# A change to a kernel

A Trainium2 kernel in Tile. Each change is traced through the code before it is run; then its result is given, and at the end why.

## The reference

~~~python
import jax, jax.numpy as jnp
from jax import lax
import numpy as np
D_MODEL = 1024
BATCH = 1
SEQ = 1024
DEPTH = 1
D_MIX = D_MODEL
D_A = D_MIX // 2
D_B = D_MIX - D_A
N_HEADS_A = 8
HEAD_DIM_A = D_A // N_HEADS_A
N_GROUPS_B = 8
GROUP_DIM_B = D_B // N_GROUPS_B
CHUNK = 128
CONV_WIDTH = 31
D_IN = 2 * D_A + 2 * D_B
D_FF = -(-8 * D_MODEL // (3 * 256)) * 256
N_MOD = 6
EPS = 1e-6
kernel_name = "hybrid_sgu_conformer_conv_adaln_block"
def rmsnorm(x, g):
    xf = x.astype(jnp.float32)
    y = xf * lax.rsqrt(jnp.mean(xf * xf, axis=-1, keepdims=True) + EPS)
    return (y * g.astype(jnp.float32)).astype(x.dtype)
def layernorm(x, g, b):
    xf = x.astype(jnp.float32)
    mu = jnp.mean(xf, axis=-1, keepdims=True)
    xc = xf - mu
    var = jnp.mean(xc * xc, axis=-1, keepdims=True)
    y = xc * lax.rsqrt(var + EPS) * g.astype(jnp.float32) + b.astype(jnp.float32)
    return y.astype(x.dtype)
def modulate(h, shift, scale):
    return h * (1 + scale[:, None, :]) + shift[:, None, :]
def spatial_gating_mixer(u, v, ln_g, ln_b, w_s, b_s):
    B, S, _ = v.shape
    v = layernorm(v, ln_g, ln_b)
    v = v.reshape(B, S // CHUNK, CHUNK, N_HEADS_A, HEAD_DIM_A)
    causal = jnp.tril(jnp.ones((CHUNK, CHUNK), dtype=bool))
    w = jnp.where(causal[None], w_s, jnp.zeros_like(w_s)).astype(v.dtype)
    mixed = jnp.einsum('hts,bcshd->bcthd', w, v) + b_s.T.astype(v.dtype)[None, None, :, :, None]
    return u * mixed.reshape(B, S, D_A)
def conformer_conv_mixer(val, gate, conv_w, conv_b, gn_g, gn_b):
    B, S, _ = val.shape
    y = val * jax.nn.sigmoid(gate)
    y = lax.conv_general_dilated(
        y, conv_w[:, None, :].astype(y.dtype), window_strides=(1,),
        padding=[(CONV_WIDTH - 1, 0)],
        dimension_numbers=('NWC', 'WIO', 'NWC'),
        feature_group_count=D_B) + conv_b.astype(y.dtype)
    y = y.reshape(B, S, N_GROUPS_B, GROUP_DIM_B)
    y = layernorm(y, gn_g.reshape(N_GROUPS_B, GROUP_DIM_B), gn_b.reshape(N_GROUPS_B, GROUP_DIM_B))
    return jax.nn.silu(y.reshape(B, S, D_B))
def setup_inputs(seed: int = 0) -> dict:
    key = jax.random.key(seed)
    ks = jax.random.split(key, 24)
    f32 = jnp.float32
    nrm = lambda k, shape, s: jax.random.normal(k, shape, f32) * s
    L = DEPTH
    return {
        "x": jax.random.normal(ks[0], (BATCH, SEQ, D_MODEL), f32),
        "c": jax.random.normal(ks[1], (BATCH, D_MODEL), f32),
        "ada_w": nrm(ks[2], (L, D_MODEL, N_MOD * D_MODEL), D_MODEL ** -0.5),
        "ada_b": nrm(ks[3], (L, N_MOD * D_MODEL), 0.02),
        "norm1_g": 1.0 + nrm(ks[4], (L, D_MODEL), 0.05),
        "w_in": nrm(ks[5], (L, D_MODEL, D_IN), D_MODEL ** -0.5),
        "b_in": nrm(ks[6], (L, D_IN), 0.02),
        "a_ln_g": 1.0 + nrm(ks[7], (L, D_A), 0.05),
        "a_ln_b": nrm(ks[8], (L, D_A), 0.02),
        "a_spatial_w": nrm(ks[9], (L, N_HEADS_A, CHUNK, CHUNK), CHUNK ** -0.5),
        "a_spatial_b": 1.0 + nrm(ks[10], (L, N_HEADS_A, CHUNK), 0.1),
        "b_conv_w": nrm(ks[11], (L, CONV_WIDTH, D_B), CONV_WIDTH ** -0.5),
        "b_conv_b": nrm(ks[12], (L, D_B), 0.02),
        "b_gn_g": 1.0 + nrm(ks[13], (L, D_B), 0.05),
        "b_gn_b": nrm(ks[14], (L, D_B), 0.02),
        "out_norm_a_g": 1.0 + nrm(ks[15], (L, D_A), 0.05),
        "out_norm_b_g": 1.0 + nrm(ks[16], (L, D_B), 0.05),
        "w_out": nrm(ks[17], (L, D_MIX, D_MODEL), D_MIX ** -0.5),
        "norm2_g": 1.0 + nrm(ks[18], (L, D_MODEL), 0.05),
        "w_ffn_in": nrm(ks[19], (L, D_MODEL, 2 * D_FF), D_MODEL ** -0.5),
        "w_ffn_out": nrm(ks[20], (L, D_FF, D_MODEL), D_FF ** -0.5),
        "ada_f_w": nrm(ks[21], (D_MODEL, 2 * D_MODEL), D_MODEL ** -0.5),
        "ada_f_b": nrm(ks[22], (2 * D_MODEL,), 0.02),
        "norm_f_g": 1.0 + nrm(ks[23], (D_MODEL,), 0.05),
    }
def reference(x, c, ada_w, ada_b, norm1_g, w_in, b_in, a_ln_g, a_ln_b, a_spatial_w,
              a_spatial_b, b_conv_w, b_conv_b, b_gn_g, b_gn_b, out_norm_a_g, out_norm_b_g,
              w_out, norm2_g, w_ffn_in, w_ffn_out, ada_f_w, ada_f_b, norm_f_g):
    c_act = jax.nn.silu(c)
    for i in range(DEPTH):
        cond = c_act @ ada_w[i] + ada_b[i]
        shift1, scale1, gate1, shift2, scale2, gate2 = jnp.split(cond, N_MOD, axis=-1)
        h = modulate(rmsnorm(x, norm1_g[i]), shift1, scale1)
        z = h @ w_in[i] + b_in[i]
        u, v, val, gate = jnp.split(z, [D_A, 2 * D_A, 2 * D_A + D_B], axis=-1)
        y_a = spatial_gating_mixer(jax.nn.gelu(u, approximate=False),
                                   jax.nn.gelu(v, approximate=False),
                                   a_ln_g[i], a_ln_b[i], a_spatial_w[i], a_spatial_b[i])
        y_b = conformer_conv_mixer(val, gate, b_conv_w[i], b_conv_b[i], b_gn_g[i], b_gn_b[i])
        y = jnp.concatenate([rmsnorm(y_a, out_norm_a_g[i]), rmsnorm(y_b, out_norm_b_g[i])], axis=-1)
        x = x + gate1[:, None, :] * (y @ w_out[i])
        h2 = modulate(rmsnorm(x, norm2_g[i]), shift2, scale2)
        g_ff, up_ff = jnp.split(h2 @ w_ffn_in[i], 2, axis=-1)
        x = x + gate2[:, None, :] * ((jax.nn.silu(g_ff) * up_ff) @ w_ffn_out[i])
    shift_f, scale_f = jnp.split(c_act @ ada_f_w + ada_f_b, 2, axis=-1)
    return modulate(rmsnorm(x, norm_f_g), shift_f, scale_f)
_drawn_inputs = setup_inputs
def setup_inputs(seed=0):
    import zlib
    import numpy as np
    out = dict(_drawn_inputs(seed))
    spreads = {}
    factors = {'b_in': 6.08,
     'a_ln_g': 5.605,
     'a_ln_b': 31.421,
     'b_conv_b': 6.118,
     'b_gn_g': 2.796,
     'b_gn_b': 8.0,
     'out_norm_a_g': 3.285,
     'out_norm_b_g': 3.325,
     'a_spatial_b': 3.05,
     'norm2_g': 4.228,
     'ada_f_b': 2.718}
    for name, (base, spread) in spreads.items():
        noise = np.random.default_rng([zlib.crc32(name.encode()), seed]).standard_normal(out[name].shape)
        drawn = base * np.exp(spread * noise) if base else spread * noise
        out[name] = __import__('jax').numpy.asarray(drawn.astype(out[name].dtype))
    for name, factor in factors.items():
        out[name] = (out[name] * factor).astype(out[name].dtype)
    return out
~~~

## The kernel

This version passes the check below. Parts that the changes do not touch are left out, as marked.

~~~python
from contextlib import ExitStack, contextmanager, nullcontext
import concourse.bass as bass
import concourse.tile as tile
from concourse import mybir
from concourse._compat import with_exitstack
F32 = mybir.dt.float32
F32R = mybir.dt.float32r
BF16 = mybir.dt.bfloat16
AF = mybir.ActivationFunctionType
ALU = mybir.AluOpType
P = 128
S = 1024
D = 1024
KD = D // P
H = 512
# ... lines 16 to 22 left out
ROUNDS = (4, 4, 3)
N_ACT = 12
N_W = 8
N_RAW = 4
# ... lines 27 to 32 left out
SHIFT1, SCALE1, GATE1, SHIFT2, SCALE2, GATE2, SHIFTF, SCALEF = range(8)
_COLS = [
# ... lines 35 to 70 left out
        self.before, self.after, self.slots = set(), [], []
# ... lines 72 to 92 left out
    for _, count in ap.ap[1:]:
# ... lines 94 to 148 left out
class Graph:
    def __init__(self, instructions, edges, stacked, reusing):
        self.steps = []
        uses, live, tiles, order, bank = {}, {}, {}, {}, {}
# ... lines 153 to 195 left out
        self.bufs = {tag: tiles[names[0]].tag_meta.bufs for tag, names in order.items()}
# ... lines 197 to 203 left out
        size = {tag: (tiles[names[0]].tag_meta.max_size_bytes // P + 31) // 32 * 32 for tag, names in order.items()}
# ... lines 205 to 220 left out
        self.free = {tag: [None if (tag, k) in graph.reuse else (0.0, []) for k in range(bufs)]
                     for tag, bufs in graph.bufs.items()}
# ... lines 223 to 280 left out
class Clock:
    def __init__(self, throttled=False, wait=0.0):
        self.wait = wait
        self.free = dict.fromkeys(ENGINES, 0.0)
# ... lines 285 to 302 left out
    def run(self, s, t):
# ... lines 304 to 315 left out
        self.free[s.engine] = t + s.issue
        return t, t + s.finish
def pick(clock, ready, waiting):
    best = None
    for e in ENGINES:
        if ready[e]:
            t = clock.free[e]
        elif waiting[e]:
            t = max(clock.free[e], waiting[e][0][0])
# ... lines 325 to 333 left out
    need, at = [len(s.before) for s in g.steps], [0.0] * count
# ... lines 335 to 352 left out
    for _ in range(count):
# ... lines 354 to 387 left out
    before = [sorted(s.before) for s in g.steps]
    need, at, tail = [len(s.after) for s in g.steps], [0.0] * count, [0.0] * count
# ... lines 390 to 400 left out
    for _ in range(count):
# ... lines 402 to 424 left out
def replay(g, order, follows, late):
    before = [set(s.before) for s in g.steps]
# ... lines 427 to 429 left out
    done, free, at, begun = [None] * len(g.steps), [0.0] * len(g.steps), {}, [0.0] * len(g.steps)
# ... lines 431 to 467 left out
        free[s.n] = clock.free[e]
        place[e] += 1
def lateness(g, seed):
    import random
    r = random.Random(seed)
    late = []
# ... lines 474 to 491 left out
        for _ in range(rounds):
# ... lines 493 to 508 left out
def block_kernel(ctx: ExitStack, tc: tile.TileContext, xT, c, ada, cols, vbias, bs, wsp,
                 wv, wu, wk, wvg, wo, wf, wfo, wfl, cst, out):
    nc = tc.nc
    V, A, G, PE = nc.vector, nc.scalar, nc.gpsimd, nc.tensor
# ... lines 513 to 519 left out
    const = ctx.enter_context(tc.tile_pool(name="const", bufs=1))
    sb = ctx.enter_context(tc.tile_pool(name="sb", bufs=1))
# ... lines 522 to 526 left out
    def mm_bank(name):
        return ps.tile([P, 512], F32, tag="mm", name=name)
    def cv_bank(name):
        return ps.tile([P, 512], F32, tag="cv", name=name, bufs=2)
    def gn_bank(name):
        return ps.tile([P, 512], F32, tag="gn", name=name, bufs=2)
    def nrm_bank(name):
        return ps.tile([P, 512], F32, tag="nrm", name=name, bufs=1)
    def act_tile(name, half=1):
        if half == 0:
            return sb.tile([P, 2, H], F32R, tag="act0", name=name, bufs=8)
        return mid.tile([P, 2, H], F32R, tag="act", name=name, bufs=N_ACT)
    def f32_tile(name):
        return mid.tile([P, 2 * H], F32, tag="act", name=name, bufs=N_ACT)
    def tmp(name, dt=F32):
        return front.tile([P, H], dt, tag="tmp", name=name, bufs=N_TMP)
    def hs(half):
        return slice(half * H, (half + 1) * H)
    c_row = sb.tile([P, D], F32, tag="raw", name="c_row", bufs=N_RAW)
    c_load = nc.sync.dma_start(c_row[0:1, :], c).ins
    colt = const.tile([P, NCOL], F32, name="colt")
    xs = [const.tile([P, S], F32, name=f"x{k}") for k in range(KD)]
    head_loads = [c_load]
    for k in range(KD):
        with issue_after(head_loads[-1]):
            head_loads.append(nc.sync.dma_start(xs[k][:, hs(0)], xT[k, :, hs(0)]).ins)
    with issue_after(head_loads[-1]):
        head_loads.append(nc.sync.dma_start(colt, cols).ins)
    def col(name, i=0):
        o = _OFF[name] + i
        return colt[:, o:o + 1]
    ones = const.tile([P, 1], F32, name="ones")
    V.memset(ones, 1.0)
    epst = const.tile([P, 1], F32, name="epst")
    V.memset(epst, EPS)
    cact = const.tile([P, D], F32, name="cact")
    for h in range(2):
        cb = cv_bank(f"c{h}")
        c_mm = PE.matmul(cb, ones[0:1].broadcast_to([1, P]), c_row[0:1, hs(h)], start=True, stop=True).ins
        silu = A.activation(cact[:, hs(h)], cb, AF.Silu).ins
    warm = const.tile([P, 1], F32, name="warm")
    with issue_after(silu):
        sqrt_table = A.activation(warm, epst, AF.Sqrt).ins
    warm_bank = mm_bank("warm")
    with issue_after(c_mm):
        for i in range(N_WARM):
            PE.matmul(warm_bank[:, 0:256], ones.broadcast_to([P, P]), ones.broadcast_to([P, 256]),
# ... lines 574 to 576 left out
    def ada_cols(i, n=1, pool=False, dst=None):
        for j in range(i, i + n):
            raw = dst
            if raw is None:
                raw = sb.tile([P, D], F32, tag="raw", name=f"ada{j}", bufs=N_RAW)
            ada_dma[j] = nc.sync.dma_start(raw, ada[j])
            if pool:
                G.tensor_tensor(raw, raw, cact, op=ALU.mult)
                A.activation(raw, raw, AF.Copy, accum_out=cond[:, j:j + 1])
                continue
            V.scalar_tensor_tensor(raw, raw, 1.0, cact, op0=ALU.mult, op1=ALU.mult,
                                   accum_out=cond[:, j:j + 1])
    def ccol(m, k, n=1):
        return cond[:, m * 8 + k:m * 8 + k + n]
# ... lines 591 to 593 left out
    def finish_shift(m, k, n):
        V.tensor_tensor(ccol(m, k, n), ccol(m, k, n), bcol(m, k, n), op=ALU.add)
    def finish_scale(m, gname, k, n):
        o = _OFF[gname] + k
        V.tensor_tensor(ccol(m, k, n), ccol(m, k, n), bcol(m, k, n), op=ALU.add)
        V.scalar_tensor_tensor(ccol(m, k, n), ccol(m, k, n), 1.0, colt[:, o:o + n],
                               op0=ALU.add, op1=ALU.mult)
    def weights(src, name, lo_eng, tag="w"):
        raw = sb.tile([P, 1024], F32, tag="raw", name=f"raw_{name}", bufs=N_RAW)
        last["load"] = nc.sync.dma_start(raw, src).ins
        pool, bufs = (sb, N_W) if tag == "w" else (mid, N_ACT)
# ... lines 605 to 607 left out
        A.activation(hi, raw, AF.Copy)
        lo_eng.tensor_tensor(lo, raw, hi.bitcast(F32), op=ALU.subtract)
# ... lines 610 to 612 left out
    def step_background():
        if background:
            background.pop(0)()
# ... lines 616 to 618 left out
    def mm3(acc, st, mv, start, stop):
        (shi, slo), (mhi, mlo) = st, mv
        PE.matmul(acc, shi, mhi, start=start, stop=False)
        PE.matmul(acc, slo, mhi, start=False, stop=False)
        PE.matmul(acc, shi, mlo, start=False, stop=stop)
# ... lines 624 to 627 left out
    def modulated(half, k, r, m_shift, m_scale, name, pool_lo=False, keep=None):
        t = tmp(f"t_{name}")
        V.scalar_tensor_tensor(t, xs[k][:, hs(half)], ccol(m_scale, k), r,
                               op0=ALU.mult, op1=ALU.mult)
        h = act_tile(name, half)
        if pool_lo or keep is not None:
            A.activation(t, t, AF.Identity, bias=ccol(m_shift, k))
            A.activation(h[:, 0, :], t, AF.Copy)
            (G if pool_lo else V).tensor_tensor(h[:, 1, :], t, h[:, 0, :].bitcast(F32), op=ALU.subtract)
            if keep is not None:
                nc.sync.dma_start(keep, t)
            return h
        A.activation(h[:, 0, :], t, AF.Identity, bias=ccol(m_shift, k))
        last["modulated"] = V.scalar_tensor_tensor(
            h[:, 1, :], t, ccol(m_shift, k), h[:, 0, :].bitcast(F32),
            op0=ALU.add, op1=ALU.subtract).ins
        return h
    def rstd(srcs, n, name, groups, add_eng, copy=False, size=H, tmp=tmp, bank=None, table=None, by_dve=()):
        bank = (bank or nrm_bank)(f"ssq_{name}")
        nq = size // P
        rows = slice(0, nq * 32)
        acc = bank[rows, 0:P]
        k = 0
        for g, count in enumerate(groups):
            run = None
            for _ in range(count):
                t = tmp(f"sq_{name}_{k}")[:, 0:size]
                if k in by_dve:
                    V.tensor_tensor(t, srcs[k], srcs[k], op=ALU.mult)
                else:
                    with issue_after(table) if table and k > max(by_dve) else nullcontext():
                        A.activation(t, srcs[k], AF.Square)
                if run is None:
                    run = t
                else:
                    add_eng.tensor_tensor(run, run, t, op=ALU.add)
                k += 1
            for q in range(nq):
                PE.matmul(acc[q * 32:(q + 1) * 32], ones.broadcast_to([P, 32]), run[:, q * P:(q + 1) * P],
                          start=g == 0, stop=g == len(groups) - 1)
        rt = sb.tile([P, P], F32, tag="rt", name=f"rt_{name}", bufs=2)[rows]
        A.activation(rt, acc, AF.Sqrt, bias=epst[rows], scale=1.0 / n)
        V.reciprocal(rt, rt)
        for q in range(nq):
            last["rstd"] = PE.matmul(
                bank[:, q * P:(q + 1) * P], col("sel_tok", q)[rows].broadcast_to([nq * 32, P]),
                rt, start=True, stop=True).ins
        if not copy:
            return bank[:, 0:size]
        r = front.tile([P, H], F32, tag="s", name=f"r_{name}", bufs=4)
        A.activation(r, bank, AF.Copy)
        return bank[:, 0:size], r
    def x_half(half):
        return [xs[k][:, hs(half)] for k in range(KD)]
    ypad = [front.tile([P, HALO + S], F32, name=f"ypad{j}") for j in range(4)]
    for j in range(4):
        G.memset(ypad[j][:, 0:HALO], 0.0)
    def glu(j, half, pv, pg):
        sg = front.tile([P, H], F32, tag="vn", name=f"sg{j}_{half}", bufs=4)
        A.activation(sg, pg, AF.Sigmoid, bias=col("b_in", 12 + j))
        o = HALO + half * H
        V.scalar_tensor_tensor(ypad[j][:, o:o + H], pv, col("b_in", 8 + j), sg,
                               op0=ALU.add, op1=ALU.mult)
# ... lines 691 to 696 left out
    def load_mixer_operands():
        nc.sync.dma_start(wt, wsp)
        G.affine_select(out=wt, in_=wt, compare_op=ALU.is_ge, fill=0.0, base=0,
# ... lines 700 to 702 left out
        raw = tmp("vb_raw")
        nc.sync.dma_start(raw, vbias.partition_broadcast(P))
        A.activation(vb, raw, AF.Copy)
        V.tensor_tensor(vb[32:33], raw[32:33], vb[32:33].bitcast(F32), op=ALU.subtract)
        A.activation(vsel, col("sel_hl"), AF.Copy)
        nc.sync.dma_start(cstt, cst)
    def spatial_bias():
        for q in range(2):
            rs = mm_bank(f"rs{q}")
            PE.matmul(rs, ones.broadcast_to([P, P]), wt[:, 4 * q:4 * q + 4, :], start=True, stop=True)
            for hh in range(4):
                hd = 4 * q + hh
                e, hp = hd % 2, hd // 2
                rows = slice(e * 64, (e + 1) * 64)
                V.scalar_tensor_tensor(bst[rows, hp, :], rs[rows, hh * P:(hh + 1) * P],
                                       col("a_ln_b", hp)[rows], bst[rows, hp, :],
                                       op0=ALU.mult, op1=ALU.add)
    r1a_bank, r1a = rstd(x_half(0), D, "n1_0", (1,) * 8, None, True, table=sqrt_table, by_dve=(3, 4, 5))
    h1 = [[None] * KD, [None] * KD]
    alloc = [cv_bank] * 2 + [gn_bank] * 2 + [mm_bank] * 3 + [nrm_bank]
    acc = {(j, vg): alloc[2 * j + vg](f"p{j}_{vg}") for j in range(4) for vg in range(2)}
    gain = const.tile([P, KD], F32, name="gain")
    V.scalar_tensor_tensor(gain, bcol(SCALE1, 0, KD), 1.0, colt[:, _OFF["norm1_g"]:_OFF["norm1_g"] + KD],
                           op0=ALU.add, op1=ALU.mult)
    for k in range(KD):
        for m, g in ((SCALE1, 0), (SHIFT1, 1)):
            with issue_after(head_loads[-1]):
                ada_cols(m * 8 + k, dst=ypad[(2 * k + g) % 4][:, HALO:HALO + D])
# ... lines 731 to 734 left out
        A.activation(ccol(SCALE1, k), ccol(SCALE1, k), AF.Identity, bias=gain[:, k:k + 1], scale=col("norm1_g", k))
        A.activation(ccol(SHIFT1, k), ccol(SHIFT1, k), AF.Identity, bias=bcol(SHIFT1, k))
        t = tmp(f"t_h1_0_{k}")
        V.tensor_tensor(t, xs[k][:, hs(0)], r1a_bank if k == 0 else r1a, op=ALU.mult)
        h = h1[0][k] = act_tile(f"h1_0_{k}", 0)
        A.activation(h[:, 0, :], t, AF.Identity, bias=ccol(SHIFT1, k), scale=ccol(SCALE1, k))
        A.activation(t, t, AF.Identity, bias=ccol(SHIFT1, k), scale=ccol(SCALE1, k))
        V.tensor_tensor(h[:, 1, :], t, h[:, 0, :].bitcast(F32), op=ALU.subtract)
        for j in range(4):
            for vg in range(2):
                mm3(acc[j, vg], unit(w_k, 4 * vg + j), full(h), k == 0, k == KD - 1)
    first_phase_loaded = ada_dma[SHIFT1 * 8 + KD - 1].ins
    for j in range(4):
        glu(j, 0, acc[j, 0], acc[j, 1])
    def vg_proj(half, js, after=None, split=0):
        for j in js:
            pr = []
            for vg in range(2):
                w = weights(wvg[2 * j + vg], f"vg{half}{vg}_{j}", G)
                b = mm_bank(f"p{half}{vg}_{j}")
                for k in range(KD):
                    late = after is not None and vg * KD + k >= split
                    with nullcontext():
                        mm3(b, unit(w, k), full(h1[half][k]), k == 0, k == KD - 1)
# ... lines 759 to 762 left out
    def v_proj(half, between=None):
        mv = const.tile([P, 4, 2], F32, name=f"mv{half}")
        sd = const.tile([P, 4], F32, name=f"sd{half}")
        vn[half] = [front.tile([P, H], F32, tag="vn", name=f"vn{half}_{i}", bufs=4) for i in range(4)]
        if not vw:
            vw.extend(weights(wv[i], f"v_{i}", G) for i in range(4))
        for tch in range(4):
            bank = mm_bank(f"v{half}_{tch}")
            tok = slice(tch * P, (tch + 1) * P)
            for k in range(KD):
                hk = h1[half][k]
                mm3(bank, (hk[:, 0, tok], hk[:, 1, tok]), unit(vw[k // 2], k % 2, 512),
                    k == 0, False)
            PE.matmul(bank, vsel.broadcast_to([P, P]), vb, start=False, stop=True)
            dst = vn[half][tch]
            A.activation(dst, bank, AF.Gelu)
            st = front.tile([P, 6], F32, tag="bn", name=f"bn{half}_{tch}", bufs=4)
            V.bn_stats(st, dst)
            V.bn_aggr(mv[:, tch, :], st)
            step_background()
            if between is not None and tch == 1:
                between()
        A.activation(sd, mv[:, :, 1], AF.Sqrt, bias=epst[:, 0:1])
        V.reciprocal(sd, sd)
        for tch in range(4):
            dst = vn[half][tch]
            V.tensor_scalar(dst, dst, mv[:, tch, 0:1], sd[:, tch:tch + 1],
                            op0=ALU.subtract, op1=ALU.mult)
    ya = [None, None]
    def ya_part(half, j):
        return ya[half][j // 2][:, hs(j % 2)]
    uw = []
    def u_proj(half):
        ya[half] = [f32_tile(f"ya{half}_{i}") for i in range(2)]
        for j in range(4):
            if half == 0:
                uw.append(weights(wu[j], f"u_{j}", G))
            pu = mm_bank(f"pu{half}_{j}")
            for k in range(KD):
                mm3(pu, unit(uw[j], k), full(h1[half][k]), k == 0, k == KD - 1)
            A.activation(ya_part(half, j), pu, AF.Gelu, bias=col("b_in", j))
    def spatial(half, bank):
        for hp in range(4):
            pm = bank(f"pm{half}_{hp}")
            for tch in range(4):
                for e in range(2):
                    o = hp * P + e * 64
# ... lines 810 to 820 stand in the diff
        for j in range(4):
            t = tmp(f"yn_{name}_{j}")
            V.scalar_tensor_tensor(t, srcs[j], col(gname, j), r, op0=ALU.mult, op1=ALU.mult)
            a = act_tile(f"y_{name}_{j}", half)
            A.activation(a[:, 0, :], t, AF.Copy)
            lo_eng.tensor_tensor(a[:, 1, :], t, a[:, 0, :].bitcast(F32), op=ALU.subtract)
            res.append(a)
        return res
    def a_out(half):
        return branch_out(half, [ya_part(half, j) for j in range(4)],
                          "out_norm_a_g", f"a{half}", (4,), G, G)
    conv_s = [None, None]
    def conv(half, jp, n_pool):
        if jp == 0:
            conv_s[half] = [front.tile([P, H], F32, tag="s", name=f"s{half}_{j}", bufs=4)
                            for j in range(4)]
        conv_pair(half, jp, n_pool, conv_s[half])
    def b_out(half):
        return branch_out(half, conv_s[half], "out_norm_b_g", f"b{half}",
                          (2, 2) if half == 0 else (4,), G, V)
    def conv_pair(half, jp, n_pool, s):
        o = half * H
        js = (2 * jp, 2 * jp + 1)
        accs = {j: cv_bank(f"cv{half}_{j}") for j in js}
        def tap_ops(j, tap):
            return ypad[j][:, o + tap:o + tap + H], col("b_conv_w", j * CW + tap)
        for tap in range(n_pool):
            for j in js:
                src, wc = tap_ops(j, tap)
                if tap == 0:
                    A.activation(s[j], src, AF.Identity, bias=col("b_conv_b", j), scale=wc)
                    continue
                prod = front.tile([P, H], F32, tag="ctmp", name=f"cp{half}_{j}_{tap}", bufs=2)
                A.activation(prod, src, AF.Copy, scale=wc)
                G.tensor_tensor(s[j], s[j], prod, op=ALU.add)
        for tap in range(n_pool, CW):
            for j in js:
                src, wc = tap_ops(j, tap)
                if tap > n_pool:
                    V.scalar_tensor_tensor(accs[j], src, wc, accs[j],
                                           op0=ALU.mult, op1=ALU.add)
                elif n_pool:
                    V.tensor_scalar(accs[j], src, wc, None, op0=ALU.mult)
                else:
                    V.tensor_scalar(accs[j], src, wc, col("b_conv_b", j),
                                    op0=ALU.mult, op1=ALU.add)
        for j in js:
            if n_pool:
                V.tensor_tensor(s[j], s[j], accs[j], op=ALU.add)
            else:
                A.activation(s[j], accs[j], AF.Copy)
        with tc.high_priority():
            group_norm(half, jp, js, s)
    def group_norm(half, jp, js, s):
        sqs = {}
        bank = {j: gn_bank(f"gn{half}_{j}") for j in js}
        b0, b1 = (bank[j] for j in js)
        for j in js:
            PE.matmul(bank[j], gcen, s[j], start=True, stop=True)
        for j in js:
            sqs[j] = front.tile([P, H], F32, tag="ctmp", name=f"gsq{half}_{j}", bufs=2)
            A.activation(sqs[j], bank[j], AF.Square)
            A.activation(s[j], bank[j], AF.Copy)
        for i, j in enumerate(js):
            for q in range(4):
                PE.matmul(b0[q * 32:(q + 1) * 32, 0:P], gind[:, 32 * i:32 * i + 32],
                          sqs[j][:, q * P:(q + 1) * P], start=i == 0, stop=i == 1)
        sd = sb.tile([P, P], F32, tag="rt", name=f"gsd{half}_{jp}", bufs=2)
        A.activation(sd, b0[:, 0:P], AF.Sqrt, bias=epst[:, 0:1])
        V.reciprocal(sd, sd)
        for i, (j, b) in enumerate(zip(js, (b1, b0))):
            for q in range(4):
                for g in range(2):
                    PE.matmul(b[g * 64:(g + 1) * 64, q * P:(q + 1) * P],
                              col("sel_grp", 8 * i + 2 * q + g).broadcast_to([P, 64]), sd,
                              start=True, stop=True)
            V.tensor_tensor(s[j], s[j], b, op=ALU.mult)
            A.activation(s[j], s[j], AF.Silu, bias=col("b_gn_b", j), scale=col("b_gn_g", j))
    def w_out(half, yl):
        for ns in ((0, 1, 2), (3, 4), (5, 6), (7,)):
            ws = {n: weights(wo[n], f"o{half}_{n}", G if half == 0 else V) for n in ns}
            banks = {n: mm_bank(f"po{half}_{n}") for n in ns}
            for part in range(2):
                for n in ns:
                    for k in range(4 * part, 4 * part + 4):
                        mm3(banks[n], unit(ws[n], k), full(yl[k]), k == 0, k == KD - 1)
            for n in ns:
                V.scalar_tensor_tensor(xs[n][:, hs(half)], banks[n], ccol(GATE1, n),
                                       xs[n][:, hs(half)], op0=ALU.mult, op1=ALU.add)
# ... lines 910 to 912 left out
    def product(bank, w_units, movs, first, cols=slice(0, H)):
        n = len(movs)
        for p, ((shi, slo), mv) in enumerate(zip(w_units, movs)):
            mhi, mlo = full(mv)
            for i, (s, m) in enumerate(((shi, mhi), (slo, mhi), (shi, mlo))):
                last_mm = PE.matmul(bank[:, cols], s, m[:, cols], start=first and p == 0 and i == 0,
                                    stop=p == n - 1 and i == 2, skip_group_check=True)
        return last_mm.ins
    h2_0 = [hbm.tile([P, H], F32, name=f"h2_0_{k}") for k in range(KD)]
    x_mid = [hbm.tile([P, S], F32, name=f"x_mid{k}") for k in range(KD)]
    ahead = [hbm.tile([P, S], F32, name=f"ahead{f}") for f in range(NF)]
    def ahead_quad(f, h2, keep):
        w = weights(wf[2 * f + 1], f"a{f}", G)
        for m in range(2):
            bank = mm_bank(f"ah{m}_{f}")
            product(bank, [unit(w, 4 * m + p) for p in range(4)], h2[4 * m:4 * m + 4], True)
            if m == 0:
                A.activation(keep[0], bank, AF.Copy)
            else:
                V.tensor_tensor(keep[1], bank, keep[0], op=ALU.add)
            nc.sync.dma_start(ahead[f][:, hs(m)], keep[m])
    background += [lambda i=i: ada_cols(GATE1 * 8 + i) for i in range(8)]
    with nullcontext():
        with issue_after(ada_dma[SHIFT1 * 8 + 5].ins):
            for k in range(KD):
                nc.sync.dma_start(xs[k][:, hs(1)], xT[k, :, hs(1)])
        u_proj(0)
        load_mixer_operands()
    with tc.high_priority():
        r1b = rstd(x_half(1), D, "n1_1", (1,) * 8, G)
    for k in range(KD):
# ... lines 944 to 949 left out
    spatial(0, gn_bank)
# ... lines 951 to 954 left out
    spatial(1, gn_bank)
# ... lines 956 to 961 left out
    with tc.high_priority():
        r2 = rstd(x_half(0), D, "n2_0", (6, 1, 1), G)
        r2_ready = last["rstd"]
        h2 = [modulated(0, k, r2, SHIFT2, SCALE2, f"h2_0_{k}", keep=h2_0[k]) for k in range(KD)]
    vg_proj(1, (3,), r2_ready, 12)
    for f in range(N_AHEAD):
        ahead_quad(f, h2, [front.tile([P, H], F32, tag="vn", name=f"ahead{m}_{f}", bufs=4)
# ... lines 969 to 974 left out
    for k in range(KD):
        nc.sync.dma_start(x_mid[k][:, hs(0)], xs[k][:, hs(0)])
    w_out(1, y1)
    for k in range(KD):
        nc.sync.dma_start(x_mid[k][:, hs(1)], xs[k][:, hs(1)])
    r2 = rstd(x_half(1), D, "n2_1", (2, 2, 2, 2), V)
# ... lines 981 to 983 left out
    def moving_tile(m, name):
        if m in MOVING:
            return ffn.tile([P, 2, H], F32R, tag=MOVING[m], name=name, bufs=4)
        return sb.tile([P, 2, H], F32R, tag="act0", name=name, bufs=8)
    def ev(name):
        return ffn.tile([P, H], F32, tag="ev", name=name, bufs=N_EV)
    def stationary(name, srcs, width, spare=None, kept={}):
        raw = []
        for i, src in enumerate(srcs):
            if spare is None:
                r = sb.tile([P, 2, width], F32, tag="raw", name=f"raw_{name}_{i}", bufs=N_RAW)
            else:
                r = spare[i].rearrange("p (a b) -> p a b", a=2)
            nc.sync.dma_start(r, src)
            raw.append(r)
        step_background()
        (a11, a12), (a21, a22) = ((r[:, 0, :], r[:, 1, :]) for r in raw)
        s3 = ffn.tile([P, H], F32, tag="s3", name=f"s3_{name}", bufs=2)[:, 0:width]
        src = {1: a11, 2: a12, 3: a12, 4: a22, 5: a21, 6: a11, 7: s3}
        res, summed = {}, []
        def put(*products):
            for m in products:
                if m in (5, 6) and not summed:
                    summed.append(m)
                    V.tensor_tensor(s3, a11, a21, op=ALU.subtract)
                    V.tensor_tensor(a21, a21, a22, op=ALU.add)
# ... lines 1010 to 1015 left out
                else:
                    w = sb.tile([P, 2, H], F32R, tag="w", name=f"w_{name}_{m}", bufs=N_W)[:, :, 0:width]
# ... lines 1018 to 1020 left out
    for f in range(N_AHEAD, N_AHEAD + N_FILL):
        t = ffn.tile([P, 2, H], F32, tag="m3", name=f"ahead_{f}", bufs=4)
# ... lines 1023 to 1025 left out
    for p in range(4):
        b11, b21, b12, b22 = (ev(f"h2_{n}_{p}") for n in ("11", "21", "12", "22"))
        for kh, (t0, t1) in enumerate(((b11, b12), (b21, b22))):
            k = p + 4 * kh
            nc.sync.dma_start(t0, h2_0[k])
            V.scalar_tensor_tensor(t1, xs[k][:, hs(1)], ccol(SCALE2, k), r2, op0=ALU.mult, op1=ALU.mult)
            A.activation(t1, t1, AF.Identity, bias=ccol(SHIFT2, k))
        res = {1: h2[p], 2: h2[4 + p]}
        def put(m, src):
            res[m] = moving_tile(m, f"h2_{p}_{m}")
            split(res[m], src, G if m in (4, 3) else V)
        V.tensor_tensor(b11, b12, b11, op=ALU.subtract)
        put(5, b11)
        G.tensor_tensor(b12, b22, b12, op=ALU.subtract)
        V.tensor_tensor(b11, b22, b11, op=ALU.subtract)
        put(6, b11)
        put(7, b12)
        G.tensor_tensor(b21, b21, b11, op=ALU.subtract)
# ... lines 1044 to 1046 left out
    sets = [[xs[k][:, hs(half)] for k in ks for half in range(2)] for ks in ((7, 3), (6, 2))]
    acts = [{m: hbm.tile([P, H], F32, name=f"acts{i}_{m}") for m in range(1, 8)} for i in range(NF // 2)]
# ... lines 1049 to 1051 left out
    def finish_tile(i, g0, g1):
# ... lines 1053 to 1060 left out
        G.tensor_tensor(b11, b12, b11, op=ALU.subtract)
        moved(i, 5, b11)
        G.tensor_tensor(b12, g1, b12, op=ALU.subtract)
        moved(i, 7, b12)
        G.tensor_tensor(g1, g1, b11, op=ALU.subtract)
        moved(i, 6, g1)
        G.tensor_tensor(g0, g0, g1, op=ALU.subtract)
        moved(i, 4, g0)
    def last_columns(*cols):
        for i in cols:
            ada_cols(GATE2 * 8 + i, dst=xs[(5, 1)[i % 2]])
# ... lines 1072 to 1074 left out
    def run(bank, st, m, first):
        product(bank, st[m], [v[m] for v in mov], first)
    order = tile_order()
    started = {}
    spare = [xs[k] for k in (0, 4)]
    def begin(f):
        i = order.index(f)
        st, put = stationary(f"f{f}", [wf[2 * f + 1].rearrange("p (a b) -> p a b", a=2),
                                       wf[2 * f].rearrange("p (a b) -> p a b", a=2)], H,
                             spare if i % 3 == 2 and i < NF - 4 else None)
        full7 = f >= n_ahead
        put(*((1, 5, 6, 2, 7, 4, 3) if full7 else (6, 5, 7, 4, 3)))
        b_bank = mm_bank(f"B_{f}")
        s1 = ev(f"s1_{f}")
        up0 = s1 if full7 else ev(f"up0_{f}")
        if full7:
            run(b_bank, st, 1, True)
            A.activation(s1, b_bank, AF.Copy)
        else:
            nc.sync.dma_start(s1, ahead[f][:, hs(0)])
            nc.sync.dma_start(up0, ahead[f][:, hs(1)])
            run(b_bank, st, 6, True)
        started[f] = full7, st, b_bank, s1, up0
    begin(order[0])
    for i, f in enumerate(order):
        full7, st, b_bank, s1, up0 = started[f]
        c_bank = cv_bank(f"C_{f}")
        u2 = ev(f"u2_{f}")
        g0, g1 = sets[i // 2 % 2][2 * (i % 2):][:2]
        def snapshot(dst):
            if full7:
                A.activation(dst, b_bank, AF.Copy)
            else:
                V.tensor_tensor(dst, b_bank, s1, op=ALU.add)
        if not full7:
            snapshot(u2)
        run(c_bank, st, 5, True)
        if full7:
            run(b_bank, st, 6, False)
            snapshot(u2)
            a_bank = gn_bank(f"A_{f}")
            run(a_bank, st, 2, True)
            V.tensor_tensor(up0, a_bank, s1, op=ALU.add)
        run(b_bank, st, 7, False)
        snapshot(g1)
        V.tensor_tensor(g1, c_bank, g1, op=ALU.add)
        A.activation(g1, g1, AF.Silu)
        if i + 1 < NF:
            begin(order[i + 1])
        run(b_bank, st, 4, False)
        if full7:
            last["silu"] = A.activation(g0, b_bank, AF.Silu).ins
        else:
            V.tensor_tensor(g0, b_bank, s1, op=ALU.add)
            last["silu"] = A.activation(g0, g0, AF.Silu).ins
        G.tensor_tensor(g0, g0, up0, op=ALU.mult)
        run(c_bank, st, 3, False)
        V.tensor_tensor(u2, c_bank, u2, op=ALU.add)
        G.tensor_tensor(g1, g1, u2, op=ALU.mult)
        finish_tile(i, g0, g1)
    flush_background()
    finish_shift(GATE2, 0, 8)
    finish_shift(SHIFTF, 0, 8)
    finish_scale(SCALEF, "norm_f_g", 0, 8)
    with issue_after(last["silu"]):
        A.activation(warm, epst, AF.Sqrt)
# ... lines 1141 to 1198 stand in the diff
    for r, pairs in enumerate(ROUNDS):
        last_round = r == len(ROUNDS) - 1
        mov = [{} for _ in range(pairs)]
        for m in (1, 5, 6, 2, 7, 4, 3):
            for p in range(pairs):
                t = ev(f"a{r}_{p}_{m}")
                nc.sync.dma_start(t, acts[f0 + p][m])
                mov[p][m] = moving_tile(m, f"fa{r}_{p}_{m}")
                split(mov[p][m], t, V)
        f0 += pairs
        src_w = wfl if last_round else wfo
        base = 0 if last_round else 8 * r
        st, b_banks, c_banks = {}, {}, {}
# ... lines 1212 to 1219 stand in the diff
            k += n
            part = slice(half * H + cols.start, half * H + cols.stop)
            V.scalar_tensor_tensor(xs[k][:, part], bank[:, cols], ccol(GATE2, k),
                                   xs[k][:, part], op0=ALU.mult, op1=ALU.add)
            return ins
        def begin_out(n):
            st[n], put = stationary(f"d{r}_{n}", [src_w[base + i].rearrange("p (a b) -> p a b", a=2)
                                                  for i in (n, n + 4)], pairs * P,
                                    kept=KEPT.get(n, {}) if last_round else {})
            put(*((1, 5, 6, 2, 7, 4, 3) if n == 0 or not last_round else (1, 2, 6, 7, 4, 5, 3)))
        if not last_round:
            begin_out(0)
            step(0, 1)
            for n in range(4):
                for m in (5, 6, 2, 7):
                    step(n, m)
                if n < 3:
                    begin_out(n + 1)
                    step(n + 1, 1)
                step(n, 4)
# ... lines 1240 to 1281 stand in the diff
           w_ffn_in, w_ffn_out, ada_f_w, ada_f_b, norm_f_g):
    import numpy as np
    import concourse.bacc as _bacc
    from concourse.bass_utils import run_bass_kernel_spmd as _run
    def arr(a):
        return np.asarray(a)
    def units(w):
        k, n = w.shape
        return w.reshape(k // P, P, n // P, P).transpose(2, 1, 0, 3).reshape(n // P, P, k)
    def pcol(v):
        return arr(v).reshape(-1, P).T
    w_in0, ffn0 = arr(w_in)[0], arr(w_ffn_in)[0]
    vg = units(w_in0[:, 1024:]).reshape(2, 4, P, D).transpose(1, 0, 2, 3).reshape(8, P, D)
    ff = units(ffn0).reshape(2, NF, P, D).transpose(1, 0, 2, 3).reshape(2 * NF, P, D)
    cw = arr(b_conv_w)[0].reshape(CW, 4, P).transpose(2, 1, 0).reshape(P, 4 * CW)
    colv = dict(ada_b=np.concatenate([pcol(arr(ada_b)[0]), pcol(ada_f_b)], axis=1),
                norm1_g=pcol(norm1_g), norm2_g=pcol(norm2_g), norm_f_g=pcol(norm_f_g),
                b_in=pcol(b_in), a_ln_g=pcol(a_ln_g), a_ln_b=pcol(a_ln_b),
                b_conv_b=pcol(b_conv_b), b_gn_g=pcol(b_gn_g), b_gn_b=pcol(b_gn_b),
                out_norm_a_g=pcol(out_norm_a_g), out_norm_b_g=pcol(out_norm_b_g), b_conv_w=cw)
    down, f0 = [], 0
    w_down, order = arr(w_ffn_out)[0].reshape(NF, P, D), tile_order()
    for m in ROUNDS:
        blk = w_down[order[f0:f0 + 2 * m:2] + order[f0 + 1:f0 + 2 * m:2]].reshape(2 * m, P, KD, P)
        down.append(blk.transpose(2, 1, 0, 3).reshape(KD, P, 2 * m * P))
        f0 += 2 * m
    wfo, wfl = np.concatenate(down[:-1], axis=0), down[-1]
    part = np.arange(P)
    same = (part[:, None] // 64 == part[None, :] // 64) / 64.0
    gind = np.zeros((P, 2, 32))
    sel_grp = np.zeros((P, 2, 4, 2))
    for i in range(2):
        for g in range(2):
            gind[part // 64 == g, i, 2 * i + g] = 1.0 / 64
            for q in range(4):
                sel_grp[32 * q + 2 * i + g, i, q, g] = 1.0
    colv.update(sel_tok=part[:, None] == 32 * np.arange(4)[None, :], sel_grp=sel_grp.reshape(P, 16),
                sel_hl=((part == 0) | (part == 32))[:, None])
    cst = np.concatenate([np.eye(P) - same, gind.reshape(P, 64)], axis=1).astype(np.float32)
    arrays = dict(
        xT=arr(x)[0].T.reshape(KD, P, S),
        c=arr(c),
        ada=np.concatenate([arr(ada_w)[0].T, arr(ada_f_w).T], axis=0).reshape(64, P, D),
        cols=np.concatenate([colv[n] for n, _ in _COLS], axis=1).astype(np.float32),
# ... lines 1326 to 1330 left out
        wk=w_in0[:, 1024:].reshape(KD, P, D),
# ... lines 1332 to 1343 left out
    args.append(nc.dram_tensor("out", (KD, P, S), F32, kind="ExternalOutput").ap())
# ... lines 1345 to 1348 left out
    return np.ascontiguousarray(o.reshape(D, S).T).reshape(1, S, D)
~~~

## The check

Each version is built for the chip and then run in the instruction-level simulator with its race detector on. The run must end, and the outputs must be finite and agree with the reference within bounds. A version can fail by a data race, a semaphore race, a deadlock, NaN or inf, wrong values, a read of memory that it has not written, or a refusal by the build. The simulator fills memory that was never written with NaN and refuses most reads of bytes that still belong to an earlier tile. Tile gives a tile its slot at its first write; tiles of one tag take their slots in the order in which the code first writes them, while other ready work may be reordered; a deadlock over slots is found when the kernel is built.

## Change 1, to the kernel above

~~~diff
--- before.py
+++ after.py
@@ -810,11 +810,12 @@
                     PE.matmul(pm[e * 64:(e + 1) * 64, tch * P:(tch + 1) * P],
                               vn[half][tch][:, o:o + 64],
                               wt[:, 2 * hp + e, :], start=True, stop=True)
+            t = tmp(f"mx{half}_{hp}")
             V.scalar_tensor_tensor(
-                pm.rearrange("p (c t) -> p c t", c=4), pm.rearrange("p (c t) -> p c t", c=4),
+                t.rearrange("p (c t) -> p c t", c=4), pm.rearrange("p (c t) -> p c t", c=4),
                 col("a_ln_g", hp), bst[:, hp:hp + 1, :].broadcast_to([P, 4, P]),
                 op0=ALU.mult, op1=ALU.add)
-            V.tensor_tensor(ya_part(half, hp), ya_part(half, hp), pm, op=ALU.mult)
+            V.tensor_tensor(ya_part(half, hp), ya_part(half, hp), t, op=ALU.mult)
     def branch_out(half, srcs, gname, name, ssq_groups, add_eng, lo_eng):
         r = rstd(srcs, DA, name, ssq_groups, add_eng)
         res = []
@@ -1141,58 +1142,59 @@
     for k in (0, 4, 1, 5, 2, 6, 3, 7):
         nc.sync.dma_start(xs[k], x_mid[k])
     pieces = [slice(0, H), slice(H, H + 256), slice(H + 256, S)]
-    sums, squares_in, norm_banks = {}, [0, 0, 0], {}
+    blocks = [P, 64, 64]
+    norm_banks, begun_sums = {}, set()
+    def piece(k, i):
+        return xs[k][:, pieces[i]]
+    spare_squares = {}
+    def square(k, i):
+        size = 4 * blocks[i]
+        free = spare_squares.get(i)
+        t = free.pop(0) if free else ev(f"sq_nf{i}_{k}")[:, 0:size]
+        A.activation(t, piece(k, i), AF.Square)
+        return t
+    def spare(i):
+        size = 4 * blocks[i]
+        wide = [sb.tile([P, D], F32, tag="raw", name=f"sqs_nf{i}_{n}", bufs=N_RAW) for n in range(2)]
+        spare_squares[i] = [w[:, q * size:(q + 1) * size] for w in wide for q in range(4)]
     def to_partitions(i, t):
-        part = pieces[i]
-        nq = (part.stop - part.start) // P
-        for q in range(nq):
-            PE.matmul(norm_banks[i][q * 32:(q + 1) * 32, 0:P], ones.broadcast_to([P, 32]),
-                      t[:, q * P:(q + 1) * P], start=squares_in[i] == 0, stop=False, skip_group_check=True)
-        squares_in[i] += 1
-    def square(k, half, cols=None, late=False):
-        part = cols or (slice(0, H) if half == 0 else slice(H, S))
-        t = ev(f"sq_nf{half}_{k}_{part.start}")[:, 0:part.stop - part.start]
-        A.activation(t, xs[k][:, part], AF.Square)
-        if not late:
-            if half not in sums:
-                sums[half] = t
+        w = blocks[i]
+        for q in range(4):
+            PE.matmul(norm_banks[i][q * 32:(q + 1) * 32, 0:w], ones.broadcast_to([P, 32]),
+                      t[:, q * w:(q + 1) * w], start=i not in begun_sums, stop=False, skip_group_check=True)
+        begun_sums.add(i)
+    def add_squares(i, tiles, run=None):
+        for k in tiles:
+            t = square(k, i)
+            if run is None:
+                run = t
             else:
-                G.tensor_tensor(sums[half], sums[half], t, op=ALU.add)
-            return
-        for i, p in enumerate(pieces):
-            if p.start >= part.start and p.stop <= part.stop:
-                to_partitions(i, t[:, p.start - part.start:p.stop - part.start])
-    def early_sums(half):
-        for i, p in enumerate(pieces):
-            if (p.start >= H) == (half == 1):
-                to_partitions(i, sums[half][:, p.start - half * H:p.stop - half * H])
+                G.tensor_tensor(run, run, t, op=ALU.add)
+        return run
     def norm(i):
-        bank, part = norm_banks[i], pieces[i]
-        nq = (part.stop - part.start) // P
-        rows = slice(0, nq * 32)
-        rt = sb.tile([P, P], F32, tag="rt", name=f"rt_nf{i}", bufs=2)[rows]
-        A.activation(rt, bank[rows, 0:P], AF.Sqrt, bias=epst[rows], scale=1.0 / D)
+        bank, w = norm_banks[i], blocks[i]
+        rt = sb.tile([P, P], F32, tag="rt", name=f"rt_nf{i}", bufs=2)[:, 0:w]
+        A.activation(rt, bank[:, 0:w], AF.Sqrt, bias=epst, scale=1.0 / D)
         V.reciprocal(rt, rt)
-        for q in range(nq):
-            PE.matmul(bank[:, q * P:(q + 1) * P], col("sel_tok", q)[rows].broadcast_to([nq * 32, P]),
+        for q in range(4):
+            PE.matmul(bank[:, q * w:(q + 1) * w], col("sel_tok", q).broadcast_to([P, P]),
                       rt, start=True, stop=True)
-    def output(i, tiles=range(KD), by_pool=()):
-        bank, part = norm_banks[i], pieces[i]
-        size = part.stop - part.start
+    def output(i, groups, by_pool=()):
+        bank, part, size = norm_banks[i], pieces[i], 4 * blocks[i]
         if by_pool:
             r = ev(f"r_nf{i}")[:, 0:size]
             A.activation(r, bank[:, 0:size], AF.Copy)
-        for k in tiles:
-            t = ev(f"of{i}_{k}")[:, 0:size]
-            if k in by_pool:
-                G.tensor_tensor(t, xs[k][:, part], r, op=ALU.mult)
-                A.activation(t, t, AF.Identity, bias=ccol(SHIFTF, k), scale=ccol(SCALEF, k))
-                nc.sync.dma_start(out[k, :, part], t)
-                continue
-            V.scalar_tensor_tensor(t, xs[k][:, part], ccol(SCALEF, k), bank[:, 0:size],
-                                   op0=ALU.mult, op1=ALU.mult)
-            A.activation(t, t, AF.Identity, bias=ccol(SHIFTF, k))
-            nc.sync.dma_start(out[k, :, part], t)
+        for ks in groups:
+            t = ev(f"of{i}_{ks[0]}")[:, 0:len(ks) * size].rearrange("p (k s) -> p k s", k=len(ks))
+            for n, k in enumerate(ks):
+                if k in by_pool:
+                    G.tensor_tensor(t[:, n, :], piece(k, i), r, op=ALU.mult)
+                    A.activation(t[:, n, :], t[:, n, :], AF.Identity, bias=ccol(SHIFTF, k), scale=ccol(SCALEF, k))
+                else:
+                    V.scalar_tensor_tensor(t[:, n, :], piece(k, i), ccol(SCALEF, k), bank[:, 0:size],
+                                           op0=ALU.mult, op1=ALU.mult)
+                    A.activation(t[:, n, :], t[:, n, :], AF.Identity, bias=ccol(SHIFTF, k))
+            nc.sync.dma_start(out[ks[0]:ks[0] + len(ks), :, part].rearrange("k p s -> p k s"), t)
     DESTS = {1: (0, 0), 2: (0, 0), 5: (4, 1), 7: (4, 1), 6: (0, 1), 3: (0, 1), 4: (4, 0)}
     KEPT = {1: {5: 5, 3: 6}, 2: {5: 7, 3: 4}, 3: {5: 3, 3: 1}}
     f0 = 0
@@ -1212,8 +1214,8 @@
         def step(n, m, cols=slice(0, H)):
             if m == 1:
                 b_banks[n] = mm_bank(f"B{r}_{n}")
-            if m == 5:
-                c_banks[n] = cv_bank(f"C{r}_{n}")
+            if m == 5 and n not in c_banks:
+                c_banks[n] = (gn_bank if last_round and n == 3 else cv_bank)(f"C{r}_{n}")
             bank = c_banks[n] if m in (5, 3) else gn_bank(f"A{r}_{n}") if m == 2 else b_banks[n]
             ins = product(bank, st[n][m], [v[m] for v in mov], m in (1, 5, 2), cols)
             k, half = DESTS[m]
@@ -1240,42 +1242,45 @@
                 step(n, 3)
             continue
         begin_out(0)
+        early = {}
         for n, m in ((0, 1), (0, 5), (0, 6), (0, 2), (0, 7), (1, 1), (0, 4), (0, 3), (1, 6), (1, 2), (1, 7),
-                     (2, 1), (1, 4), (2, 2), (2, 6), (3, 1), (2, 7), (3, 2), (3, 6), (2, 4), (1, 5), (3, 7),
-                     (2, 5), (3, 4)):
+                     (2, 1), (1, 4), (2, 2), (2, 6), (3, 1), (2, 7), (3, 2), (3, 6), (2, 4), (3, 7), (3, 4)):
             if m == 1 and n:
                 begin_out(n)
             last_ins = step(n, m)
             if m in (2, 4):
                 if n == m == 2:
                     norm_banks[0] = nrm_bank("ssq_nf0")
-                square(n if m == 2 else n + 4, 0, late=n == 3)
-            elif (n, m) in ((0, 7), (1, 5), (2, 5)):
-                square(n + 4, 1)
+                k = n if m == 2 else n + 4
+                if n < 3:
+                    early[0] = add_squares(0, (k,), early.get(0))
+                else:
+                    to_partitions(0, square(k, 0))
+            elif (n, m) == (3, 7):
+                to_partitions(0, early[0])
             elif (n, m) == (0, 3):
-                square(0, 1)
-            if (n, m) == (3, 7):
-                early_sums(0)
+                for i in (1, 2):
+                    early[i] = add_squares(i, (0, 4))
     with issue_after(last_ins):
-        step(1, 3)
-        square(1, 1)
         norm(0)
-        step(2, 3)
-        norm_banks[1], norm_banks[2] = gn_bank("ssq_nf1"), mm_bank("ssq_nf2")
-        square(2, 1, late=True)
-        early_sums(1)
-        step(3, 5)
-        square(7, 1, late=True)
-        output(0, (0, 1, 2, 4), by_pool=())
-        for part in pieces[1:]:
-            step(3, 3, slice(part.start - H, part.stop - H))
-            square(3, 1, part, late=True)
-    with tc.high_priority():
-        norm(1)
-        norm(2)
-    output(0, (3, 5, 6, 7), by_pool=(3, 5))
-    output(1)
-    output(2)
+        output(0, [(k,) for k in range(KD)], by_pool=(2, 5))
+        for i in (1, 2):
+            cols = slice(pieces[i].start - H, pieces[i].stop - H)
+            spare(i)
+            for n in (1, 2, 3):
+                step(n, 5, cols)
+            norm_banks[i] = (gn_bank, mm_bank)[i - 1](f"ssq_nf{i}")
+            early[i] = add_squares(i, (5, 6, 7), early[i])
+            to_partitions(i, early[i])
+            step(1, 3, cols)
+            step(2, 3, cols)
+            to_partitions(i, add_squares(i, (1, 2)))
+            step(3, 3, cols)
+            to_partitions(i, square(3, i))
+            with tc.high_priority():
+                norm(i)
+        output(1, [(k, k + 1) for k in range(0, KD, 2)])
+        output(2, [(k, k + 1) for k in range(0, KD, 2)])
     fix_order(tc, edges, ("mid", "front"), "ffn")
 def kernel(x, c, ada_w, ada_b, norm1_g, w_in, b_in, a_ln_g, a_ln_b, a_spatial_w, a_spatial_b,
            b_conv_w, b_conv_b, b_gn_g, b_gn_b, out_norm_a_g, out_norm_b_g, w_out, norm2_g,
~~~

### Trace

1. The diff by hunk.
 - `spatial`: the `V.scalar_tensor_tensor` result goes to a new `tmp` tile `mx{half}_{hp}` instead of back into PSUM tile `pm`, and the multiply reads `t`.
 - Final norm helpers: `blocks = [P, 64, 64]`. Squares come from `ev` or from slices of two `raw` tiles per piece. The sums use four quadrants for every piece, and `output` writes groups of tiles with one DMA each.
 - `step`: C banks are created once, and that of `n == 3` in the last round comes from tag `gn`.
 - Last round: (1,5) and (2,5) leave the main list. All 5s and 3s of n = 1, 2, 3 run after it, in column halves. Sums are gathered in `early`.

2. `spatial`. Is the new form legal, and who writes `t`? `pm` is the only PSUM input; `bst` and `col("a_ln_g", hp)` are in SBUF, and every operand starts at partition 0. The output covers 4 × 128 = 512 columns, all of `t`, before the multiply reads it. `ya_part` and `t` are then both SBUF inputs starting in quadrant 0, so the Trainium skill's two-input hang condition on VectorE is not met. A `tmp` slot is released by the multiply on the same engine, so no slot is held across later work. The `front` pool still serves `tmp` in the later `modulated` calls, so it is open. `tmp` stays at [P, 512], so no space is added.

3. Coverage of piece 0, by the new list.
 - (0,2): `early[0]` = square of tile 0; (0,4) adds tile 4; (1,2) adds 1; (1,4) adds 5; (2,2) adds 2; (2,4) adds 6.
 - (3,2): `to_partitions(0, square(3, 0))`; (3,7): the early sum; (3,4): tile 7.
 
 Does the bank exist at (3,2)? `norm_banks[0] = nrm_bank("ssq_nf0")` runs at (2,2), three pairs earlier. Is (2,4) before (3,7)? The list reads `(3, 6), (2, 4), (3, 7), (3, 4)`, so yes. Half 0 of tile n receives products 1 and 2 and half 0 of tile n+4 receives product 4 only, so each square reads a finished tile. All eight are counted once.

4. Coverage of pieces 1 and 2. At (0,3), `add_squares(i, (0, 4))` reads half 1 of tile 0 (products 6 and 3) and of tile 4 (7 and 5). (0,5), (0,6) and (0,7) precede it, so both are final. In the tail, `step(n, 5, cols)` completes tiles 5, 6, 7 in those columns, since (1,7), (2,7), (3,7) ran in the list. Then 5, 6, 7 join `early[i]`; `step(1, 3)` and `step(2, 3)` finish 1 and 2; `step(3, 3)` finishes 3. The total is 0, 4, 5, 6, 7 + 1, 2 + 3, eight tiles.

5. `to_partitions` start flags. Could one quadrant's start clear another's sums? `begun_sums.add(i)` comes after the q loop, so the first call sets start on all four quadrants. The Trainium skill's PSUM page limits a clear to the bank × the quadrants written, and each matmul writes 32 partitions. Later calls accumulate on columns whose bits are set. With w = 64, q = 3 reads `t[:, 192:256]`, inside the 256-wide square.

6. `norm`. For w = 64 the Sqrt reads `bank[:, 0:64]` on 128 partitions, all written by q = 0..3. `col("sel_tok", q)` is one at partition 32q, so the output columns q·64..q·64+63 receive row 32q of `rt`: tokens 64q + j, the order in which they were summed. The first broadcast matmul overwrites columns that the Sqrt has read, ordered through `rt`. Four such starts in one bank clear bits but not data, and nothing accumulates later.

7. C banks in column halves. Does the second half's start destroy the first? For n = 1:
 - `step(1, 5, 0:256)` starts, then 9 matmuls (3 pairs × 3) accumulate, and VectorE adds into `xs[5]`;
 - `step(1, 3, 0:256)` accumulates onto it with first False;
 - `step(1, 5, 256:512)` starts and clears the bank's bits.
 
 By then columns 0:256 take no more accumulation. VectorE's read of them is ordered before the later PE write because same-bank pairs of engines within a tile are serialized. Between 5 and 3 of one half no start hits that bank, because n = 1, 2, 3 have different banks. `if m == 5 and n not in c_banks` keeps the second call from taking a new tile. This closes.

8. PSUM slots.
 - `cv`, 2 slots: C_0 ends at (0,3); C_1 and C_2 then hold both, with no further `cv` request.
 - `gn`, 2 slots: A_0 to A_3, each done once VectorE adds it; then C_3, then `ssq_nf1`. C_3 is held to the end and the other slot serves `ssq_nf1`.
 - `mm`: B_0 to B_3 then `ssq_nf2`, all B banks being finished in the list.
 - `nrm`: one tile here.
 
 No request waits for a tile whose last use comes after it.

9. Weights held longer. Are the 5 and 3 products of n = 1, 2, 3 safe while more `w` tiles are made? `KEPT` names exactly 5 and 3 for n = 1, 2, 3, passed as `kept`. The body of that branch is left out. Values 5, 6, 7, 4, 3, 1 are six distinct keys, consistent with spare places in the moving tags, where the last round has 3 pairs against 4 buffers (for key 1 the tag is `act0`: products 1 and 2 of 3 pairs, 6 tiles against 8 buffers). The printed order of `put` is unchanged, so only the reading moment moves. The hidden branch is not guessed further.

10. `ev` and `raw` slots. At (0,3) the live `ev` tiles are `early[0]`, `early[1]`, `early[2]` and one square: 4. In the tail: `early[1]`, `early[2]`, `r` and an output tile, again 4. The value of `N_EV` is left out, but the h2 loop already holds b11, b21, b12, b22 together, so 4 exist. Tail squares avoid `ev`: per piece 3 + 2 + 1 = 6 slices out of 8, four in the first `raw` tile and two in the second. Two pieces take 4 `raw` tiles, `N_RAW = 4`; earlier raw tiles are released by weight preparation. Each slice is fully written by Square before GpSimd or PE reads it.

11. `output`. For a pair, `t` is [P, 2, 256] and `out[...]` rearranged is [P, 2, 256]; partitions stay in dim 0 of the SBUF side. For a single tile it is [P, 1, 512]. Tiles 2 and 5 of piece 0 go to GpSimd, whose inputs are `xs` and the SBUF copy `r`, never PSUM. Both branches give x·r·scale + shift. Groups cover 0..7 for each piece.

12. Names. `def spare(i)` rebinds the list `spare` that `begin` closes over. All `begin` calls finish before that line, and `stationary` has its own parameter, default None, in the last round. `cols` is rebound after its only printed use as input, in the `colt` load. `issue_after(last_ins)` only holds later PE instructions behind one already traced, so it adds no cycle.

13. Weighing. No fault was found. The riskiest new access is the second-half `step(n, 5, cols)` with start into a bank whose first half already holds a finished sum; it is closed by `step(n, 3, cols)` and its VectorE add being traced in the same pass of `for i in (1, 2)`. The residual doubt is the left-out `kept` branch and slot counts. The forecast is a pass.

Verdict before the run: it passes the check (chance of passing: 87 in 100).

### Result

The version passed the check.

## Why change 1 passed

A near version gave wrong values:

~~~text
output 0 (1, 1024, 1024): relative error 4.132e-02 (under 2e-2 is asked for); farthest at (0, 430, 807): 13.792991638183594 for 12.461225509643555
~~~

From that version to this one:

~~~diff
--- before.py
+++ after.py
@@ -1256,7 +1256,7 @@
                     early[0] = add_squares(0, (k,), early.get(0))
                 else:
-                    if m == 2:
-                        to_partitions(0, early[0])
                     to_partitions(0, square(k, 0))
+            elif (n, m) == (3, 7):
+                to_partitions(0, early[0])
             elif (n, m) == (0, 3):
                 for i in (1, 2):
~~~

The place it could most easily have broken is where the running sum `early[0]` is handed to PE. `add_squares(0, (k,), early.get(0))` is called for tile 6 at `(2, 4)`, and the list runs `(3, 2), (3, 6), (2, 4), (3, 7), (3, 4)`. The branch `elif (n, m) == (3, 7): to_partitions(0, early[0])` reads the sum one entry after that add, so piece 0 collects 0, 4, 1, 5, 2, 6 through the sum and 3 and 7 directly.

The near version called `to_partitions(0, early[0])` at `(3, 2)`, two entries before `(2, 4)`. Its matmuls read the sum while it held only five of its six squares, those of tiles 0, 4, 1, 5 and 2; tile 6 was added in place afterwards and nothing read the sum again. The program order is a legal read followed by a write, so no race appears, only finite wrong values.

The message fits: token 430 lies in piece 0 (0 to 511), and 13.79 against 12.46 is larger in magnitude, as a sum of squares that is too small makes the reciprocal root too large. That the missing tile explains the whole 4.132e-02 is likely; the message names no line. The deciding rule, that a sum is read only after its last add is traced, comes from the code.

On a chip. No chip run of this version is shown, and a pass in the simulator leaves that open.

The trace in hindsight. Step 3 decided it: it asked "Is (2,4) before (3,7)?" and counted all eight tiles once, which is exactly what the near version broke. Its "three pairs earlier" is false: from `(2, 2)` to `(3, 2)` is four entries, with three between them; the conclusion stands. Step 7's "starts, then 9 matmuls" is one too many: `product` issues nine in all, of which the first starts and eight accumulate; its conclusion stands too. Step 13 ranked the second-half start as the riskiest access, while the run of the near version shows the reading point of `early[0]` as a proven one. Step 9 rests on the left-out `kept` branch, and step 10 infers the size of `N_EV` from other loops. The pass settles both for the simulator: the kept products and the slots suffice in this build.

To carry over. When a running sum is accumulated across a hand-ordered list of steps, find the entry that makes the last add and check that the one read of the sum is traced after it, since Tile orders an early read without complaint.
